# A change to a kernel

A Trainium2 kernel in raw Bass. Each change is traced through the code before it is run; then its result is given, and at the end why.

## The inputs

From the reference program:

~~~python
D_MODEL = 1024
BATCH = 1
SEQ = 256
DEPTH = 1
A_HEADS = 8
A_HEAD_DIM = 64
A_WIDTH = A_HEADS * A_HEAD_DIM
MOBA_BLOCK = 256
MOBA_TOPK = 3
MOBA_Q_CHUNK = 32
B_HEADS = 8
B_NOPE = 64
B_ROPE = 32
B_V = 64
B_WIDTH = B_HEADS * B_V
Q_LORA = 256
KV_LORA = 128
MLA_Q_BLOCK = 128
PEER_HEADS = 8
PEER_NKEYS = 128
PEER_EXPERTS = PEER_NKEYS * PEER_NKEYS
PEER_HALF = 128
PEER_QDIM = 2 * PEER_HALF
PEER_TOPK = 16
PEER_TOKEN_CHUNK = 128
ROPE_THETA = 10000.0
RMS_EPS = 1e-6
IN_WIDTHS = (A_WIDTH, A_WIDTH, A_WIDTH, Q_LORA, KV_LORA, B_ROPE, D_MODEL, D_MODEL)
IN_TOTAL = 3 * A_WIDTH + Q_LORA + KV_LORA + B_ROPE + 2 * D_MODEL
DEPTH_2 = 2
PLE_DIM = 256
N_EVEN = (DEPTH_2 + 1) // 2
N_ODD = DEPTH_2 // 2
A_WIDTH_2 = D_MODEL // 2
A_GROUPS = 4
A_GROUP_DIM = A_WIDTH_2 // A_GROUPS
A_CHUNK = 128
B_HEADS_2 = 4
B_HEAD_DIM = (D_MODEL // 2) // B_HEADS_2
B_WIDTH_2 = B_HEADS_2 * B_HEAD_DIM
B_CONV = 4
B_CHUNK = 64
C_HEADS = 8
C_HEAD_DIM = D_MODEL // (2 * C_HEADS)
Q_BLOCK = 128
def setup_inputs(seed=0):
    out = dict(first_inputs(seed))
    for name, value in second_inputs(seed + 1).items():
        if name != "x":
            out[name + "_2"] = value
    return out
def setup_inputs(seed=0):
    import zlib
    import numpy as np
    out = dict(_drawn_inputs(seed))
    spreads = {}
    factors = {'mix_norm_g': 7.725,
     'q_norm_g': 8.0,
     'kv_norm_g': 8.0,
     'ffn_norm_g': 26.08,
     'gmlp_v_gain_2': 3.643,
     'gdn_a_log_2': 3.092,
     'attn_q_gain_2': 2.991,
     'attn_k_gain_2': 3.301,
     'diff_lambda_2': 5.582,
     'ln_ple_2': 5.002}
    for name, (base, spread) in spreads.items():
        noise = np.random.default_rng([zlib.crc32(name.encode()), seed]).standard_normal(out[name].shape)
        drawn = base * np.exp(spread * noise) if base else spread * noise
        out[name] = __import__('jax').numpy.asarray(drawn.astype(out[name].dtype))
    for name, factor in factors.items():
        out[name] = (out[name] * factor).astype(out[name].dtype)
    return out
~~~

## The kernel

This version passes the check below. Parts that the changes do not touch are left out, as marked.

~~~python
from contextlib import ExitStack
import math
import numpy as np
import concourse.bass as bass
from concourse import mybir
F32 = mybir.dt.float32
F32R = mybir.dt.float32r
BF16 = mybir.dt.bfloat16
FP16 = mybir.dt.float16
U32 = mybir.dt.uint32
I32 = mybir.dt.int32
ACT = mybir.ActivationFunctionType
ALU = mybir.AluOpType
AX_X = mybir.AxisListType.X
P = 128
SEQ, D = 256, 1024
NT = SEQ // P
# ... lines 18 to 21 left out
A_H, A_DH = 8, 64
B_H, B_NOPE, B_ROPE, B_V = 8, 64, 32, 64
B_DK = B_NOPE + B_ROPE
Q_LORA, KV_LORA = 256, 128
VC_W = 512 + Q_LORA + KV_LORA + B_ROPE
# ... lines 27 to 106 left out
PLAN, FIRST = chunk_plan()
# ... lines 108 to 118 left out
SOLVE = [
    ("a", "kbT", "kT", -1), ("aT", "kT", "kbT", -1),
    ("N2", "N1T", "N1", 1), ("N2T", "N1", "N1T", 1),
    ("Y+", "YT", "N2", 2), ("YT+", "N2", "YT", 2),
    ("N4", "N2T", "N2", 3), ("N4T", "N2", "N2T", 3),
    ("Y+", "YT", "N4", 6), ("YT+", "N4", "YT", 6),
    ("N8", "N4T", "N4", 7),
    ("Y+", "YT", "N8", 10), ("YT+", "N8", "YT", 10),
    ("P1", "L1T", "Y", 11),
    ("Y-", "YT", "P1", 13), ("YT-", "P1", "YT", 13),
    ("P2", "L2T", "Y", 14),
    ("YT-", "P2", "YT", 16),
    ("u", "YT", "VB", 17), ("wT", "KBE", "YT", 17), ("qkT", "kT", "qT", -1),
# ... lines 132 to 137 left out
def share(semaphore, signals):
    base, shared = 0, {}
    for name, count in signals:
        shared[name] = (semaphore, base)
        base += count
    return shared
SHARED = {
    **share("acc_read_dve", [("ev_" + g, 2 if g == "kvup" else 4) for g in (
        "qk", "vc", "qup", "kvup", "br_a", "br_b", "wout", "v", "out_e", "mlp0",
        "v1", "out_o", "mlp1")]),
    **share("raw_qk1", [("raw_q1", 4), ("raw_k1", 4)]),
# ... lines 149 to 166 stand in the diff
    **share("small_pool", [("rope_b", 2), ("rope_q", 1), ("l2_r", 1), ("vb", 1), ("zg", 1), ("v_mean", 1), ("kd", 1), ("v_r", 1),
                           ("gv", 1), ("dec_q", 1), ("o_r", 2),
                           ("o1_r", 4)]),
    **share("small_pe", [("gcT", 2), ("gcrow", 2), ("mix", 2)]),
}
def program(nc, ins, out):
    ctx = ExitStack()
    with ctx:
# ... lines 175 to 178 left out
        def sem(name):
            name = SHARED.get(name, (name, 0))[0]
            if name not in sems:
                sems[name] = ctx.enter_context(nc.semaphore(name))
            return sems[name]
        def upto(name, value):
            return value + SHARED.get(name, (name, 0))[1]
# ... lines 186 to 198 left out
        ident = small("ident", [P, P])
# ... lines 200 to 247 left out
        def big(name, kb, shape, dtype=F32):
            assert kb * KB + 4 * int(np.prod(shape[1:])) <= 128 * KB, name
            return at(name, BIG + int(kb * KB), shape, dtype)
# ... lines 251 to 253 left out
        QK = big("QK", 0, [P, NT, 16, 64])
        VC = big("VC", 8, [P, NT, VC_W])
        GA = big("GA", 16, [P, NT, D])
# ... lines 257 to 264 stand in the diff
        QTB = big("QTB", 64, [P, 2 * B_H, SEQ])
# ... lines 266 to 272 stand in the diff
        ang_k = big("ang_k", 118.75, [P, NT, 2, N_FREQ])
        CN = big("CN", 106, [P, NT, 384])
        mx = big("mx", 119.5, [P, 16, 2])
        sums = big("sums", 119.625, [P, 16, 2])
# ... lines 277 to 362 left out
        acc = [ctx.enter_context(nc.psum_tensor(f"acc{i}", [P, 512], F32)) for i in range(4)]
        col = [ctx.enter_context(nc.psum_tensor(f"col{i}", [P, 512], F32)) for i in range(2)]
        mb = [ctx.enter_context(nc.psum_tensor(f"mb{i}", [P, 512], F32)) for i in range(2)]
# ... lines 366 to 419 left out
        def acc_full(eng, g, bank):
            if bank < 3:
                eng.wait_ge(sem("acc_full"), 3 * GROUPS.index(g) + bank + 1)
# ... lines 423 to 427 left out
        def _(sp):
            sp.dma_start(X[:, 0, :], x_dram[:, 0, :]).then_inc(sem("x0_in"), 16)
            sp.dma_start(cols[:, :], ins["cols"]).then_inc(sem("cols_in"), 16)
            def load(j, src=None, i=0):
                s = j % RING
                use = j // RING + i
                if j >= RING:
                    sp.wait_ge(sem(f"hi{s}"), upto(f"hi{s}", use))
                    sp.wait_ge(sem(f"lo{s}"), upto(f"lo{s}", use))
# ... lines 437 to 442 left out
            while j < len(PLAN):
# ... lines 444 to 462 left out
                if j in LOOPS:
                    with sp.Fori(0, LOOPS[j]) as i:
                        for q in range(4):
                            name, kind, b = PLAN[j + q][:3]
                            n = i * (PLAN[j + 4 + q][2] - b) + b
                            src = ins[name][n] if kind == "col" else ins[name][bass.ds(n * P, P), :]
# ... lines 469 to 473 left out
            for b in range(4):
                t, c = b // 2, slice((b % 2) * 512, (b % 2 + 1) * 512)
# ... lines 476 to 480 left out
        def _(pe):
            mm = nc.tensor.matmul
            def chunk_in(j, i=0):
# ... lines 484 to 490 stand in the diff
                if by_half:
                    turns = [(t, n) for n in range(2) for t in order]
# ... lines 493 to 500 stand in the diff
                        pe.wait_ge(sem(freed), upto(freed, freed_at(t, n)))
                    mm(o, hi(t), w_hi[:, s, a:b], start=first, stop=False)
                    mm(o, hi(t), w_lo[:, s, a:b], start=False, stop=False)
                    m = mm(o, lo(t), w_hi[:, s, a:b], start=False, stop=last)
                    if last and i < 3:
                        m.then_inc(sem("acc_full"), 1)
                m.then_inc(sem(f"used{s}"), 1)
            def row_group(g, freed, hi=None, lo=None, blocks=None, norm=None, before=None,
                          stream=None, last_by_half=False, **chunk):
                j0 = FIRST[g]
                hi = hi or (lambda k: lambda t: hT_hi[:, k, t * P:(t + 1) * P])
                lo = lo or (lambda k: lambda t: hT_lo[:, k, t * P:(t + 1) * P])
                count = last_of[g] - j0 + 1
                for k in range(count):
                    b = k if blocks is None else blocks[k]
                    if norm is not None:
                        block_in(norm, k)
                    if stream and b % 2 == 0:
                        pe.wait_ge(sem(stream + "_E"), upto(stream + "_E", b // 2 + 1))
                    if before and k in before[::2]:
                        before[before.index(k) + 1]()
                    row_chunk(j0 + k, 0, hi(b), lo(b), k == 0, k == count - 1, freed,
                              by_half=last_by_half and k == count - 1, **chunk)
            def col_chunk(j, i, bank, norm=None, hi=hT_hi, lo=hT_lo):
# ... lines 525 to 528 left out
                o = col[bank][:, 0:SEQ]
# ... lines 530 to 551 left out
            def fills(name, banks, n0=0):
                for b, parts in enumerate(banks):
                    if b + n0 >= 2:
                        pe.wait_ge(sem(name + "_E"), upto(name + "_E", b + n0 - 1))
                    for c, src in parts:
                        rows_, n = src.shape[1], src.shape[0]
                        m = pe.transpose(mb[b % 2][0:rows_, c:c + n], src, ident[:, :])
                    m.then_inc(sem(name + "_T"), 1)
            pe.wait_ge(sem("ident"), 2)
            for _ in range(WARM):
                mm(acc[3][:, 0:P], ident[:, :], ident[:, :], start=True, stop=True)
# ... lines 563 to 567 left out
            row_group("qk", None, norm=T_START)
            row_group("vc", "ev_qk")
            def a_maps():
                pe.wait_ge(sem("rope_a"), upto("rope_a", 1))
                fills("qa", [[(kk * SEQ + t * P, QR[:, t, 2 * (2 * b + kk):2 * (2 * b + kk) + 2, :]
                               .rearrange("p h d -> p (h d)")) for kk in range(2) for t in range(NT)]
                             for b in range(4)])
            def c_maps():
                pe.wait_ge(sem("qa_E"), upto("qa_E", 4))
                pe.wait_ge(sem("cn"), upto("cn", 1))
                fills("c", [[(kk * SEQ + t * P, CN[:, t, k * P:(k + 1) * P])
                             for kk, k in enumerate(ks) for t in range(NT)] for ks in ((0, 1), (2,))])
            row_group("ga", "ev_vc", before=(2, a_maps, 6, c_maps))
            pe.wait_ge(sem("cT"), upto("cT", 3))
            def from_c(base):
                return (lambda k: lambda t: cT_hi[:, base + k, t * P:(t + 1) * P],
                        lambda k: lambda t: cT_lo[:, base + k, t * P:(t + 1) * P])
            row_group("qup", "ev_ga", *from_c(0))
            def qk_of(u):
                if u < A_H:
# ... lines 588 to 602 stand in the diff
                for c in range(3):
                    m = pe.transpose(mb[u % 2][:, c * P:(c + 1) * P], probs[:, c * P:(c + 1) * P],
                                     ident[:, :])
                m.then_inc(sem(done), 1)
            def values(u, pt, v, o, done):
# ... lines 608 to 624 stand in the diff
                    pe.wait_ge(sem("rope_q"), upto("rope_q", 1))
                if b == 4:
                    pe.wait_ge(sem("rope_b"), upto("rope_b", 2))
                for kk in range(2):
                    for t in range(NT):
                        m = pe.transpose(
# ... lines 631 to 644 stand in the diff
                if u == 0:
                    pe.wait_ge(sem("kv_act"), 2)
                if kk == 0:
                    chunk_in(j)
                w = slice(kk * 512, kk * 512 + 512)
                for t in range(NT):
                    if u == 8:
                        pe.wait_ge(sem("ev_gb"), upto("ev_gb", t + 1))
                    rows_ = slice(t * P, (t + 1) * P)
                    mm(acc[2 + t][:, :], hT_hi[:, k, rows_], w_hi[:, s, w], start=u % 8 == 0, stop=False)
                    mm(acc[2 + t][:, :], hT_hi[:, k, rows_], w_lo[:, s, w], start=False, stop=False)
                    m = mm(acc[2 + t][:, :], hT_lo[:, k, rows_], w_hi[:, s, w], start=False,
                           stop=u % 8 == 7)
                    if u % 8 == 7 and t == 0:
# ... lines 659 to 699 stand in the diff
            fills("m", merged[0:2])
            def second_merged():
                pe.wait_ge(sem("ev_br_b"), upto("ev_br_b", 4))
                fills("m", merged[2:4], n0=2)
            row_group("wout", "ev_br_b", stream="m", before=(2, second_merged),
                      freed_at=lambda t, n: 2 * n + t + 1)
# ... lines 706 to 719 left out
            for n in range(16):
                if n == 2:
                    for t in range(NT):
                        have_rstd(pe, R_QUERY, t)
                        m = mm(acc[2][:, t * P:(t + 1) * P],
                               rstd[:, t:t + 1].to_broadcast([P, P]), ident[:, :],
# ... lines 726 to 729 left out
                col_chunk(FIRST["query"] + n, 0, n % 2, norm=T_QUERY if n == 0 else None,
                          hi=hq_hi, lo=hq_lo)
                if n in (5, 8, 12):
                    key_scores((5, 8, 12).index(n))
            def u_chunk(q, r):
# ... lines 735 to 742 left out
                for k in range(KD):
                    mm(both, wh[:, k, :], hT[:, :, k, :], start=k == 0, stop=k == KD - 1,
                       skip_group_check=True)
# ... lines 746 to 758 left out
            def v_round(r, first=False, last=False):
                for q in range(4):
                    n = r * 4 + q
                    hi, lo = (W0_hi, W0_lo) if first and q < 2 else (W_hi, W_lo)
# ... lines 763 to 779 left out
            for n in range(LOOPED, HALF):
                if n == HALF - 2:
                    pe.wait_ge(sem("sc"), 8)
                    pe.wait_ge(sem("picks"), upto("picks", 1))
# ... lines 784 to 788 left out
            pe.wait_ge(sem("pk_E"), upto("pk_E", 2))
# ... lines 790 to 1025 left out
            def values_w(n, k):
                j, kk = FIRST["v1"] + 4 * n + k // 2, k % 2
# ... lines 1028 to 1050 left out
            def scores1(w):
# ... lines 1052 to 1056 left out
                mm(col[w % 2][:, P:3 * P], q[:, P:2 * P], k, start=True, stop=True).then_inc(
# ... lines 1058 to 1147 left out
        def _(act):
            f = nc.scalar.activation
            counts = {}
            def then(ins, name):
                counts[name] = counts.get(name, 0) + 1
                ins.then_inc(sem(name), 1)
                act.wait_ge(sem(name), upto(name, counts[name]))
            def split(j, i=0):
# ... lines 1156 to 1160 left out
                f(w_hi[:, s, 0:w], w_raw[:, s, 0:w], ACT.Copy).then_inc(sem(f"hi{s}"), 1)
            done = [0]
# ... lines 1163 to 1173 left out
            def turned(turn, dst=hT_hi, behind=()):
                for k in range(KD):
                    if k % 2 == 0:
                        act.wait_ge(sem("xnT"), 4 * (turn - (turn > T_EXPERTS)) + k // 2 + 1)
                    f(dst[:, k, :], banks_of(turn)[k // 2][:, (k % 2) * SEQ:(k % 2 + 1) * SEQ],
                      ACT.Copy, scale=gain_of(turn, k)).then_inc(sem("hT_hi"), 1)
# ... lines 1180 to 1190 left out
            def stream_hi(name, fills=range(4)):
                for b in fills:
                    act.wait_ge(sem(name + "_T"), upto(name + "_T", b + 1))
                    f(hT_hi[:, 2 * b:2 * b + 2, :].rearrange("p k s -> p (k s)"), mb[b % 2][:, :],
                      ACT.Copy).then_inc(sem(name + "_H"), 1)
# ... lines 1196 to 1201 left out
            for t in range(NT):
                act.wait_ge(sem("x1_in" if t else "x0_in"), 16)
                for h in range(2):
                    c = slice(h * 512, (h + 1) * 512)
# ... lines 1206 to 1208 left out
            act.wait_ge(sem("angles"), upto("angles", 1))
# ... lines 1210 to 1213 left out
            for t in range(NT):
                then(f(junk[:, 0, 0:Q_LORA], VC[:, t, 512:512 + Q_LORA], ACT.Square,
                       accum_out=stat[:, t:t + 1]), "css")
                then(f(junk[:, 0, 0:KV_LORA], VC[:, t, 768:768 + KV_LORA], ACT.Square,
# ... lines 1218 to 1223 left out
            for b in range(4):
                act.wait_ge(sem("qa_T"), upto("qa_T", b + 1))
                f(QTA[:, 2 * b:2 * b + 2, :].rearrange("p a s -> p (a s)"), mb[b % 2][:, :],
                  ACT.Copy, scale=-A_DH ** -0.5 if b < 2 else 1.0).then_inc(sem("qa_E"), 1)
            split_to(FIRST["qup"] + 2)
            f(warm, epsc, ACT.Sigmoid)
            split_to(FIRST["qup"] + 3)
            evacuate("ga", halves(GA), ACT.Sigmoid, "ev_ga", R_START)
            split_to(FIRST["gb"] + 1)
# ... lines 1233 to 1240 stand in the diff
                        act.wait_ge(sem("gb_full"), half + 1)
                    else:
                        used(act, FIRST["gb"] + 4 * half + 3)
                    f(GB[:, t, half * 512:(half + 1) * 512], acc[2 + t][:, :], ACT.Copy,
                      scale=rstd[:, t:t + 1]).then_inc(sem("ev_gb"), 1)
            for u in range(A_H + B_H):
                act.wait_ge(sem("masked"), u + 1)
                if u >= 2:
                    act.wait_ge(sem("pT"), upto("pT", u - 1))
                f(Pr[:, u % 2, 0:P], Sm[:, u % 2, 0:P], ACT.Exp, bias=mx[:, u, 0:1], scale=-1.0,
                  accum_out=sums[:, u, 0:1]).then_inc(sem("exp0"), 1)
                f(Pr[:, u % 2, P:3 * P], Sm[:, u % 2, P:3 * P], ACT.Exp, bias=mx[:, u, 1:2],
                  scale=-1.0, accum_out=sums[:, u, 1:2]).then_inc(sem("exp"), 1)
                if u == 1:
                    for n in range(2):
                        acc_full(act, "kvup", 2 + n)
                        kv = acc[2 + n][:, :].rearrange("p (h d) -> p h d", h=4)
                        f(KF[:, 1, 4 * n:4 * n + 4, 0:B_NOPE], kv[:, :, 0:B_NOPE], ACT.Copy)
                        f(VB[:, 1, 4 * n:4 * n + 4, :], kv[:, :, B_NOPE:], ACT.Copy).then_inc(
                            sem("kv_act"), 1)
                if u:
                    copy_probs(u, PT, "pT", "pv", u - 1, "pT_E")
                if u == 1:
                    split_to(FIRST["gb"] + 4)
                if u >= 3 and u % 2:
# ... lines 1266 to 1280 stand in the diff
            split_to(FIRST["wout"] + 4)
            stream_hi("m")
            split_to(FIRST["query"] + 3)
# ... lines 1284 to 1286 left out
            def key_scores(b):
                for t in range(NT):
                    act.wait_ge(sem("scT"), 2 * b + t + 1)
                    f(SC[:, t, 4 * b:4 * b + 4, :].rearrange("p a n -> p (a n)"), mb[t][:, :],
                      ACT.Copy, scale=rstd[:, t:t + 1]).then_inc(sem("sc"), 1)
            for n in range(16):
                if n == 3:
                    for k in range(KD):
                        if k % 2 == 0:
                            act.wait_ge(sem("fullT"), k + 2)
                        f(hT_hi[:, k, :], block_of(T_EXPERTS, k), ACT.Copy).then_inc(
# ... lines 1298 to 1302 left out
                f(QPT[:, n, :], col[n % 2][:, 0:SEQ], ACT.Copy).then_inc(sem("qp"), 1)
# ... lines 1304 to 1315 left out
            def keep_gates(s):
# ... lines 1317 to 1320 left out
                f(act_e[:, known:NKEYS, tok], gate[:, known:NKEYS, :], ACT.Copy).then_inc(
# ... lines 1322 to 1339 left out
            for n in range(LOOPED - 4, HALF):
                if n == HALF - 6:
                    act.wait_ge(sem("best"), upto("best", 1))
# ... lines 1343 to 1347 left out
            act.wait_ge(sem("pk_E"), upto("pk_E", 2))
# ... lines 1349 to 1357 left out
            def first_hi(q):
                f(W0_hi[:, q, :], act_e[:, q, :], ACT.Copy).then_inc(sem("W_hi"), 1)
# ... lines 1360 to 1364 left out
            def gated_hi(r, q):
# ... lines 1366 to 1369 left out
                f(W_hi[:, q, :], act_e[:, c, :], ACT.Copy).then_inc(sem("W_hi"), 1)
# ... lines 1371 to 1442 left out
            def odd_maps(ns):
                for n in ns:
                    act.wait_ge(sem("fT_T"), upto("fT_T", n + 1))
                    f(fT[:, n % 4, n // 4, :, :].rearrange("p h d -> p (h d)"), mb[1][:, :],
                      ACT.Copy).then_inc(sem("fT_A"), 1)
# ... lines 1448 to 1476 left out
            for s, (result, _, _, _) in enumerate(SOLVE):
# ... lines 1478 to 1483 left out
                for t in range(NT):
                    if result in PLAIN:
                        n = NT * s + t
                        act.wait_ge(sem("sv"), n + 1)
                        f(plain[result][:, t, :, :].rearrange("p h f -> p (h f)"),
                          solve_banks[n % 6][:, :], ACT.Copy).then_inc(sem("sv_A"), 1)
# ... lines 1490 to 1496 left out
            def delta_hi(t):
                act.wait_ge(sem("oc_T"), upto("oc_T", 3 + t))
                f(hT_hi[:, 4:8, t * P:(t + 1) * P], mb[t][:, :].rearrange("p (k s) -> p k s", k=4),
                  ACT.Copy).then_inc(sem("oc_H"), 1)
# ... lines 1501 to 1506 left out
            def mlp(layer):
                j0 = FIRST[f"mlp{layer}"]
                f0 = layer * D_FF // P
                def relu2(blk, j, i, s):
# ... lines 1511 to 1513 left out
                    f(H_r[:, s, :], col[s][:, 0:SEQ], ACT.Relu).then_inc(sem("relu"), 1)
# ... lines 1515 to 1568 left out
            for b in range(4):
                act.wait_ge(sem("qm_T"), upto("qm_T", b + 1))
                f(QKT[:, 2 * b:2 * b + 2, :].rearrange("p a s -> p (a s)"), mb[b % 2][:, :],
                  ACT.Copy).then_inc(sem("qm_E"), 1)
# ... lines 1573 to 1582 left out
            def o1_hi(b, bank):
                act.wait_ge(sem("o1_T"), b + 1)
                f(hT_hi[:, 2 * b:2 * b + 2, :].rearrange("p k s -> p (k s)"), bank[:, :],
                  ACT.Copy).then_inc(sem("o1_H"), 1)
# ... lines 1587 to 1615 left out
        def _(pool):
            g = nc.gpsimd
            counts = {}
            def then(ins, name):
                counts[name] = counts.get(name, 0) + 1
                ins.then_inc(sem(name), 1)
                pool.wait_ge(sem(name), upto(name, counts[name]))
# ... lines 1623 to 1635 left out
            def rest(j, i=0):
                s = j % RING
                pool.wait_ge(sem(f"hi{s}"), upto(f"hi{s}", j // RING + 1 + i))
# ... lines 1639 to 1641 left out
                g.tensor_tensor(w_lo[:, s, 0:w], w_raw[:, s, 0:w], w_hi[:, s, 0:w].bitcast(F32),
                                ALU.subtract).then_inc(sem(f"lo{s}"), 1)
# ... lines 1644 to 1692 left out
            def rotate_key():
                pool.wait_ge(sem("ev_vc"), upto("ev_vc", 4))
                pool.wait_ge(sem("rope_a"), upto("rope_a", 1))
# ... lines 1696 to 1703 left out
                g.tensor_tensor(rk[4], rk[0], rk[1], ALU.subtract).then_inc(sem("rope_k"), 1)
# ... lines 1705 to 1710 left out
            def rotate_queries():
# ... lines 1712 to 1721 left out
                g.tensor_tensor(x1, rq[0], rq[1], ALU.subtract).then_inc(sem("rope_p"), 1)
# ... lines 1723 to 1829 left out
        def _(dve):
            v = nc.vector
            counts = {}
            def then(ins, name="dve"):
                counts[name] = counts.get(name, 0) + 1
                ins.then_inc(sem(name), 1)
                dve.wait_ge(sem(name), upto(name, counts[name]))
            def go(ins, name="dve"):
                counts[name] = counts.get(name, 0) + 1
                ins.then_inc(sem(name), 1)
            def over(ap, shape, axis):
                return ap.unsqueeze(axis).to_broadcast(shape)
# ... lines 1842 to 1848 left out
            def turned(turn, hi=hT_hi, lo=hT_lo, behind=()):
                for k in range(KD):
                    if k % 2 == 0:
                        dve.wait_ge(sem("hT_hi"), KD * turn + k + 2)
                    v.scalar_tensor_tensor(
# ... lines 1854 to 1856 left out
                        op0=ALU.mult, op1=ALU.subtract).then_inc(sem("hT"), 1)
                    if k in behind:
                        early_lo(behind.index(k))
            def stream_T(name, fills=range(4)):
                for b in fills:
                    dve.wait_ge(sem(name + "_H"), upto(name + "_H", b + 1))
                    k = slice(2 * b, 2 * b + 2)
                    v.tensor_tensor(hT_lo[:, k, :].rearrange("p k s -> p (k s)"), mb[b % 2][:, :],
                                    hT_hi[:, k, :].bitcast(F32).rearrange("p k s -> p (k s)"),
                                    ALU.subtract).then_inc(sem(name + "_E"), 1)
# ... lines 1867 to 1900 left out
            def early_lo(j):
                s, w = j % RING, PLAN[j][4]
                dve.wait_ge(sem(f"hi{s}"), upto(f"hi{s}", j // RING + 1))
                if j >= RING:
                    used(dve, j - RING)
                v.tensor_tensor(w_lo[:, s, 0:w], w_raw[:, s, 0:w], w_hi[:, s, 0:w].bitcast(F32),
                                ALU.subtract).then_inc(sem(f"lo{s}"), 1)
# ... lines 1908 to 1928 left out
            then(v.tensor_scalar(a_flat, a_flat, 3.1415925, -3.1415925, ALU.min, ALU.max), "angles")
# ... lines 1930 to 1933 left out
            def rotate(part, op, name):
# ... lines 1935 to 1938 left out
                for t in range(NT):
                    go(v.tensor_tensor(QR[:, t, :, lo_], QK[:, t, :, lo_], cos[t], ALU.mult))
                    go(v.tensor_tensor(held[t], QK[:, t, :, hi_], sin[t], ALU.mult))
# ... lines 1942 to 1949 left out
            rotate(0, ALU.subtract, "dve")
            dve.wait_ge(sem("rope_half"), 1)
            rotate(1, ALU.add, "rope_a")
            dve.wait_ge(sem("rope_half"), 2)
            evac("vc", lambda t, n: VC[:, t, 512 * n:(512, VC_W)[n]], R_START)
            dve.wait_ge(sem("crms"), upto("crms", 2))
            then(v.reciprocal(stat[:, 8:12], stat[:, 4:8]))
            for t in range(NT):
                for m, (a, b) in enumerate(((0, Q_LORA), (Q_LORA, Q_LORA + KV_LORA))):
                    i = v.tensor_scalar(CN[:, t, a:b], VC[:, t, 512 + a:512 + b],
                                        stat[:, 8 + 2 * m + t:9 + 2 * m + t], None, ALU.mult)
                    then(i, "cn" if (t, m) == (1, 1) else "dve")
            for k in range(3):
                dve.wait_ge(sem("c_T"), upto("c_T", k // 2 + 1))
                hi_lo_gain(cT_hi[:, k, :], cT_lo[:, k, :],
                           mb[k // 2][:, (k % 2) * SEQ:(k % 2 + 1) * SEQ],
                           cols[:, C_QN + k:C_QN + k + 1], "cT")
            evac("qup", lambda t, n: QB[:, t, 4 * n:4 * n + 4, :].rearrange("p h d -> p (h d)"))
            def masked(dst, src, mask, low, name):
                for t, (a, b) in enumerate(((0, P), (P, 3 * P))):
# ... lines 1970 to 1986 stand in the diff
                masked(Sm[:, u % 2, :], col[u % 2], causal, mx[:, u, :], "masked")
                if u == 1:
                    for n in range(2):
                        acc_full(dve, "kvup", n)
                        kv = acc[n][:, :].rearrange("p (h d) -> p h d", h=4)
# ... lines 1992 to 1999 stand in the diff
                    heads_ = QTB[0:B_DK, 2 * b:2 * b + 2, :].rearrange("p a s -> p (a s)")
                    turned_ = mb[(u + 1) % 2][0:B_DK, :]
                    if b < 4:
# ... lines 2003 to 2017 stand in the diff
            halves = [(t, n) for n in range(2) for t in range(NT)]
            gated = {}
            def merge_gate(i):
                t, n = halves[i]
                if i < 3:
                    acc_full(dve, "br_b", i)
                else:
                    used(dve, last_of["br_b"])
# ... lines 2026 to 2028 left out
                go(v.tensor_tensor(a[:, :], a[:, :], GB[:, t, n * 512:(n + 1) * 512], ALU.mult))
                gated[i] = counts["dve"]
            def merge_add(i):
                t, n = halves[i]
                c = slice(n * 512, (n + 1) * 512)
# ... lines 2034 to 2042 left out
            stream_T("m", (0,))
            merge_add(2)
            stream_T("m", (1,))
# ... lines 2046 to 2058 left out
            for k in range(KD):
                if k % 2 == 0:
                    dve.wait_ge(sem("hT_hi"), KD * T_EXPERTS + k + 2)
                v.tensor_tensor(hT_lo[:, k, :], block_of(T_EXPERTS, k),
                                hT_hi[:, k, :].bitcast(F32), ALU.subtract).then_inc(sem("hT"), 1)
# ... lines 2064 to 2139 left out
            then(v.tensor_tensor(bv, bv, over(stat[:, 16:32], [P, 16, TOPK], 2), ALU.mult), "picks")
# ... lines 2141 to 2146 left out
            then(v.tensor_copy(i1T[:, :], mb[0][:, SEQ:2 * SEQ]), "pk_E")
            dve.wait_ge(sem("pk_T"), upto("pk_T", 2))
            then(v.tensor_copy(i2T[:, :], mb[1][:, 0:SEQ]), "pk_E")
# ... lines 2150 to 2183 left out
            def gated_lo(c, q, hi=W_hi, lo=W_lo):
                dve.wait_ge(sem("W_hi"), c + 1)
                v.tensor_tensor(lo[:, q, :], act_e[:, c, :], hi[:, q, :].bitcast(F32),
                                ALU.subtract).then_inc(sem("W_lo"), 1)
# ... lines 2188 to 2208 left out
            def weight_lo(j, i):
                s = j % RING
                dve.wait_ge(sem(f"hi{s}"), upto(f"hi{s}", j // RING + 1 + i))
                used(dve, j - RING, i)
                v.tensor_tensor(w_lo[:, s, :], w_raw[:, s, :], w_hi[:, s, :].bitcast(F32),
                                ALU.subtract).then_inc(sem(f"lo{s}"), 1)
# ... lines 2215 to 2385 left out
            def delta_lo(t):
                dve.wait_ge(sem("oc_H"), upto("oc_H", 3 + t))
                s = slice(t * P, (t + 1) * P)
                v.tensor_tensor(hT_lo[:, 4:8, s], mb[t][:, :].rearrange("p (k s) -> p k s", k=4),
                                hT_hi[:, 4:8, s].bitcast(F32), ALU.subtract).then_inc(
# ... lines 2391 to 2423 left out
            def mlp(layer):
                j0 = FIRST[f"mlp{layer}"]
                f0 = layer * D_FF // P
                def squares(blk, s):
# ... lines 2428 to 2430 left out
                    v.tensor_tensor(H_lo[:, s, :], H_q[s], H_hi[:, s, :].bitcast(F32),
                                    ALU.subtract).then_inc(sem("H"), 1)
# ... lines 2433 to 2531 left out
            def o1_lo(b, bank):
                dve.wait_ge(sem("o1_H"), upto("o1_H", b + 1))
                k = slice(2 * b, 2 * b + 2)
                v.tensor_tensor(hT_lo[:, k, :].rearrange("p k s -> p (k s)"), bank[:, :],
                                hT_hi[:, k, :].bitcast(F32).rearrange("p k s -> p (k s)"),
                                ALU.subtract).then_inc(sem("o1_E"), 1)
# ... lines 2538 to 2580 left out
def kernel(**inputs):
# ... lines 2582 to 2634 left out
    ins = {k: nc.dram_tensor(f"in_{k}", x.shape, mybir.dt.from_np(x.dtype),
# ... lines 2636 to 2640 left out
~~~

## The check

Each version is built for the chip and then run in the instruction-level simulator with its race detector on. The run must end, and the outputs must be finite and agree with the reference within bounds. A version can fail by a data race, a semaphore race, a deadlock, NaN or inf, wrong values, a read of memory that it has not written, or a refusal by the build. The simulator fills memory that was never written with NaN and refuses most reads of bytes that still belong to an earlier tile.

## Change 1, to the kernel above

~~~diff
--- before.py
+++ after.py
@@ -149,18 +149,18 @@
     **share("acc_read_act", [("ev_ga", 4), ("ev_gb", 4), ("ev_zba", 2), ("ev_uv", 4), ("ev_gate0", 4),
                              ("ev_q1", 4), ("ev_k1", 4), ("ev_gate1", 4)]),
     **share("x_gated", [("x_ple0", 4), ("x_ple1", 4)]),
-    **share("filled", [("qa_T", 4), ("c_T", 2), ("pT", 16), ("y_T", 2), ("m_T", 4),
+    **share("filled", [("qa_T", 4), ("c_T", 2), ("pT", 16), ("m_T", 4),
                        ("pk_T", 2), ("tok_T", 6), ("fT_T", 8), ("oc_T", 4), ("qm_T", 4), ("km_T", 4),
                        ("aT", 8)]),
-    **share("fill_read_dve", [("qb_E", 8), ("yA_E", 2), ("y_E", 2), ("m_E", 4), ("pk_E", 2),
+    **share("fill_read_dve", [("qb_E", 8), ("m_E", 4), ("pk_E", 2),
                               ("tok_E", 6), ("fT_E", 4), ("oc_E", 4), ("km_E", 4), ("o1_E", 4)]),
     **share("fill_read_act", [("qa_E", 4), ("pT_E", 16), ("fT_A", 4), ("qm_E", 4)]),
-    **share("stream_hi", [("yA_H", 2), ("y_H", 2), ("m_H", 4), ("oc_H", 4), ("o1_H", 4)]),
+    **share("stream_hi", [("yA_H", 2), ("yB_H", 2), ("m_H", 4), ("oc_H", 4), ("o1_H", 4)]),
     **share("small_act", [("trig", 1), ("crms", 2), ("best_exp", 1), ("alog", 1), ("sp_exp", 1), ("beta", 1),
                           ("sp_ln", 1), ("l2_ss", 1), ("egc", 1), ("qd", 1),
                           ("kbe", 1), ("v_ss", 1), ("o_ss", 2),
                           ("lam_exp", 1), ("qk_root", 2), ("o1_ss", 4)]),
-    **share("small_dve", [("angles", 1), ("rope_a", 1), ("cn", 1), ("cT", 3), ("y", 4), ("best", 1), ("picks", 1),
+    **share("small_dve", [("angles", 1), ("rope_a", 1), ("cn", 1), ("cT", 3), ("best", 1), ("picks", 1),
                           ("x_final", 4), ("sp", 2), ("g_ready", 1), ("k_map", 1),
                           ("q_map", 1), ("kb_map", 1), ("kd_factor", 1), ("y0", 1), ("oc", 3), ("lam_dots", 2),
                           ("o1", 4)]),
@@ -257,8 +257,8 @@
         GB = big("GB", 24, [P, NT, D])
         QR = big("QR", 32, [P, NT, 16, 64])
         QTA = big("QTA", 40, [P, 8, SEQ])
-        yA_hi = big("yA_hi", 40, [P, 4, SEQ], F32R)
-        yA_lo = big("yA_lo", 44, [P, 4, SEQ], F32R)
+        yB_hi = big("yB_hi", 40, [P, 4, SEQ], F32R)
+        yB_lo = big("yB_lo", 44, [P, 4, SEQ], F32R)
         QB = big("QB", 48, [P, NT, B_H, B_DK])
         KF = big("KF", 54, [P, NT, B_H, B_DK])
         VB = big("VB", 60, [P, NT, B_H, B_V])
@@ -266,7 +266,8 @@
         Sm = big("Sm", 80, [P, 2, 3 * P])
         Pr = big("Pr", 83, [P, 2, 3 * P])
         PT = big("PT", 86, [P, 2, 3 * P])
-        Y = big("Y", 90, [P, 2, NT, 8, 64])
+        yA_hi = big("yA_hi", 90, [P, 4, SEQ], F32R)
+        yA_lo = big("yA_lo", 94, [P, 4, SEQ], F32R)
         rope_t = big("rope_t", 114, [P, NT, 16, 32])
         rope_u = big("rope_u", 109, [P, NT, 16, 32])
         ang = big("ang", 118, [P, NT, 2, N_FREQ])
@@ -484,7 +485,7 @@
                 pe.wait_ge(sem(f"hi{j % RING}"), upto(f"hi{j % RING}", j // RING + i + 1))
                 pe.wait_ge(sem(f"lo{j % RING}"), upto(f"lo{j % RING}", j // RING + i + 1))
             def row_chunk(j, i, hi, lo, first, last, freed=None, second_half=None, order=range(NT),
-                          t0_freed=None, by_half=False, freed_at=lambda t, n: 2 * t + n + 1):
+                          bank_free=None, by_half=False, freed_at=lambda t, n: 2 * t + n + 1):
                 s = j % RING
                 chunk_in(j, i)
                 turns = [(t, n) for t in order for n in range(2)]
@@ -493,8 +494,8 @@
                 for i, (t, n) in enumerate(turns):
                     if t and n == 0 and second_half:
                         second_half()
-                    if t == 0 and n == 0 and t0_freed:
-                        pe.wait_ge(sem(t0_freed[0]), upto(*t0_freed))
+                    if bank_free:
+                        bank_free(t, n)
                     a, b = splits_of(j)[n]
                     o = acc[2 * t + n][:, 0:b - a]
                     if first and freed:
@@ -588,15 +589,19 @@
                     r = slice(64 * (u % 2), 64 * (u % 2) + 64)
                     return QTA[r, u // 2, :], QTA[r, 4 + u // 2, :]
                 return QTB[0:B_DK, u - A_H, :], QTB[0:B_DK, u, :]
-            def scores(u):
-                if u >= 2:
-                    pe.wait_ge(sem("masked"), u - 1)
-                if u >= A_H and u % 2 == 0:
-                    pe.wait_ge(sem("qb_E"), upto("qb_E", u - A_H + 2))
-                q, k = qk_of(u)
-                mm(col[u % 2][:, 0:P], q[:, 0:P], k[:, 0:P], start=True, stop=True)
-                mm(col[u % 2][:, P:3 * P], q[:, P:2 * P], k, start=True, stop=True).then_inc(
-                    sem("scores"), 1)
+            def scores(*units):
+                for u in units:
+                    if u >= 2:
+                        pe.wait_ge(sem("masked"), u - 1)
+                    if u >= A_H and u % 2 == 0:
+                        pe.wait_ge(sem("qb_E"), upto("qb_E", u - A_H + 2))
+                for u in units:
+                    q, k = qk_of(u)
+                    mm(col[u % 2][:, 0:P], q[:, 0:P], k[:, 0:P], start=True, stop=True)
+                for u in units:
+                    q, k = qk_of(u)
+                    mm(col[u % 2][:, P:3 * P], q[:, P:2 * P], k, start=True, stop=True).then_inc(
+                        sem("scores"), 1)
             def causal_fills(u, probs, done, freed):
                 if u >= 2:
                     pe.wait_ge(sem(freed), upto(freed, u - 1))
@@ -608,17 +613,21 @@
                 mm(o(0), pt[:, 0:P], v(0), start=True, stop=True)
                 mm(o(1), pt[:, P:2 * P], v(0), start=True, stop=False)
                 mm(o(1), pt[:, 2 * P:3 * P], v(1), start=False, stop=True).then_inc(sem(done), 1)
-            def head_values(u):
-                pe.wait_ge(sem("pT_E"), upto("pT_E", u + 1))
-                if u == 0:
+            def pair_values(p):
+                b, kk = p % 4 // 2, p % 2
+                pe.wait_ge(sem("pT_E"), upto("pT_E", 2 * p + 2))
+                if p == 0:
                     pe.wait_ge(sem("ev_kvup"), upto("ev_kvup", 2))
-                if u == A_H:
-                    pe.wait_ge(sem("y"), upto("y", 2))
-                h = u % 8
-                v = ((lambda kt: VC[:, kt, h * 64:(h + 1) * 64]) if u < A_H else
-                     (lambda kt: VB[:, kt, h, :]))
-                values(u, PT[:, u % 2, :], v,
-                       lambda t: acc[t][:, h * 64:(h + 1) * 64], "pv")
+                if p >= 4 and kk == 0:
+                    pe.wait_ge(sem("yA_E"), b + 1)
+                for kt in range(NT):
+                    for hh in range(2):
+                        h = 2 * p % 8 + hh
+                        v = VC[:, kt, h * 64:(h + 1) * 64] if p < 4 else VB[:, kt, h, :]
+                        o = acc[b][64 * hh:64 * hh + 64, kk * SEQ + kt * P:(kk + 1) * SEQ]
+                        pt = PT[:, hh, 0:2 * P] if kt == 0 else PT[:, hh, 2 * P:3 * P]
+                        m = mm(o, v, pt, start=kt == 0, stop=kt == 1, skip_group_check=True)
+                m.then_inc(sem("pv"), 1)
             def b_map(u):
                 b = (u - 4) // 2 + 4 * (u % 2)
                 if b == 0:
@@ -631,14 +640,6 @@
                             mb[(u + 1) % 2][0:B_DK, kk * SEQ + t * P:kk * SEQ + (t + 1) * P],
                             (QB if b < 4 else KF)[:, t, 2 * (b % 4) + kk, :], ident[:, :])
                 m.then_inc(sem("qb_T"), 1)
-            def y_map(br, b, bank, done):
-                for kk in range(2):
-                    for t in range(NT):
-                        h = 2 * (2 * b + kk)
-                        m = pe.transpose(bank[:, kk * SEQ + t * P:kk * SEQ + (t + 1) * P],
-                                         Y[:, br, t, h:h + 2, :].rearrange("p h d -> p (h d)"),
-                                         ident[:, :])
-                m.then_inc(sem(done), 1)
             def gate_b(u):
                 j, kk = FIRST["gb"] + u // 2, u % 2
                 s, k = j % RING, 2 * (u // 2 % 4) + u % 2
@@ -659,41 +660,38 @@
                         m.then_inc(sem("gb_full"), 1)
                 if kk:
                     m.then_inc(sem(f"used{s}"), 1)
-            scores(0)
-            scores(1)
+            scores(0, 1)
             row_group("kvup", "ev_qup", *from_c(2))
             for u in range(A_H + B_H):
-                pe.wait_ge(sem("exp"), u + 1)
+                pe.wait_ge(sem("probs"), u + 1)
                 if 5 <= u <= 12:
                     pe.wait_ge(sem("qb_E"), upto("qb_E", u - 4))
-                if 13 <= u <= 14:
-                    pe.wait_ge(sem("yA_E"), upto("yA_E", u - 12))
                 causal_fills(u, Pr[:, u % 2, :], "pT", "pT_E")
-                if u + 2 < A_H + B_H:
+                if u + 2 < A_H:
+                    if u % 2 == 0:
+                        scores(u + 2, u + 3)
+                elif u + 2 < A_H + B_H:
                     scores(u + 2)
-                if u:
-                    head_values(u - 1)
+                if u and u % 2 == 0:
+                    pair_values(u // 2 - 1)
                 if 4 <= u <= 11:
+                    pe.wait_ge(sem("pT_E"), upto("pT_E", u))
                     b_map(u)
-                if 12 <= u <= 13:
-                    y_map(0, u - 12, mb[(u + 1) % 2], "yA_T")
                 gate_b(u)
-            head_values(A_H + B_H - 1)
-            def yb_maps():
-                pe.wait_ge(sem("y"), upto("y", 4))
-                for b in range(2):
-                    y_map(1, b, mb[b], "y_T")
-            pe.wait_ge(sem("yA_E"), upto("yA_E", 2))
+            pair_values(A_H - 1)
+            def after_gate_b(t, n):
+                if t:
+                    pe.wait_ge(sem("ev_gb"), upto("ev_gb", 3 + n))
+                else:
+                    pe.wait_ge(sem("yB_E"), n + 1)
+            def of(m):
+                return lambda k: lambda t: m[:, k, t * P:(t + 1) * P]
+            pe.wait_ge(sem("yA_E"), 2)
             for k in range(4):
-                if k == 0:
-                    pe.wait_ge(sem("ev_gb"), upto("ev_gb", 4))
-                if k == 2:
-                    yb_maps()
-                row_chunk(FIRST["br_a"] + k, 0, lambda t: yA_hi[:, k, t * P:(t + 1) * P],
-                          lambda t: yA_lo[:, k, t * P:(t + 1) * P], k == 0, k == 3,
+                row_chunk(FIRST["br_a"] + k, 0, of(yA_hi)(k), of(yA_lo)(k), k == 0, k == 3,
                           order=(1, 0) if k == 0 else range(NT),
-                          t0_freed=("y", 4) if k == 0 else None)
-            row_group("br_b", "ev_br_a", stream="y", last_by_half=True)
+                          bank_free=after_gate_b if k == 0 else None)
+            row_group("br_b", "ev_br_a", of(yB_hi), of(yB_lo), last_by_half=True)
             merged = [[(kk * SEQ + t * P, M[:, t, (2 * b + kk) * P:(2 * b + kk + 1) * P])
                        for kk in range(2) for t in range(NT)] for b in range(4)]
             pe.wait_ge(sem("ev_br_b"), upto("ev_br_b", 2))
@@ -1233,8 +1231,12 @@
             def copy_probs(u, dst, full, free, n, signal):
                 act.wait_ge(sem(full), upto(full, n + 1))
                 if n >= 2:
-                    act.wait_ge(sem(free), upto(free, n - 1))
+                    act.wait_ge(sem(free), n // 2)
                 f(dst[:, n % 2, :], mb[n % 2][:, 0:3 * P], ACT.Copy).then_inc(sem(signal), 1)
+            def heads_hi(m, b, name, pairs):
+                act.wait_ge(sem("pv"), pairs)
+                f(m[:, 2 * b:2 * b + 2, :].rearrange("p k s -> p (k s)"), acc[b][:, :],
+                  ACT.Copy).then_inc(sem(name), 1)
             def gate_b(half):
                 for t in range(NT):
                     if t == 0:
@@ -1266,15 +1268,14 @@
                     split_to(FIRST["gb"] + 4 + (u - 1) // 2)
                 if u == 8:
                     gate_b(0)
-                if 12 <= u <= 13:
-                    b = u - 12
-                    act.wait_ge(sem("yA_T"), b + 1)
-                    f(yA_hi[:, 2 * b:2 * b + 2, :].rearrange("p k s -> p (k s)"), mb[(u + 1) % 2][:, :],
-                      ACT.Copy).then_inc(sem("yA_H"), 1)
+                if u in (5, 9):
+                    heads_hi(yA_hi, (u - 5) // 4, "yA_H", (u - 1) // 2)
+                if u == 13:
+                    heads_hi(yB_hi, 0, "yB_H", 6)
             copy_probs(0, PT, "pT", "pv", A_H + B_H - 1, "pT_E")
             gate_b(1)
+            heads_hi(yB_hi, 1, "yB_H", 8)
             split_to(FIRST["br_a"] + 4)
-            stream_hi("y", range(2))
             split_to(FIRST["br_b"] + 4)
             for t in range(NT):
                 f(GB[:, t, :], GB[:, t, :], ACT.Sigmoid).then_inc(sem("gb_gate"), 1)
@@ -1970,17 +1971,25 @@
                     i = v.tensor_tensor_reduce(dst[:, a:b], src[:, a:b], mask[:, a:b], 1.0, -LOWEST,
                                                ALU.add, ALU.min, low[:, t:t + 1])
                 i.then_inc(sem(name), 1)
-            def branch_out(br):
-                dve.wait_ge(sem("exp"), 8 * br + 8)
-                then(v.reciprocal(sums[:, 8 * br:8 * br + 8, :], sums[:, 8 * br:8 * br + 8, :]))
-                dve.wait_ge(sem("pv"), 8 * br + 8)
-                for t in range(NT):
-                    then(v.tensor_tensor(Y[:, br, t, :, :],
-                                         acc[t][:, :].rearrange("p (h d) -> p h d", h=8),
-                                         over(sums[:, 8 * br:8 * br + 8, t], [P, 8, 64], 2),
-                                         ALU.mult), "y")
+            def normed(u):
+                dve.wait_ge(sem("exp"), u + 1)
+                then(v.reciprocal(sums[:, u, :], sums[:, u, :]))
+                for t, (a, b) in enumerate(((0, P), (P, 3 * P))):
+                    p = Pr[:, u % 2, a:b]
+                    i = v.tensor_scalar(p, p, sums[:, u, t:t + 1], None, ALU.mult)
+                    if t == 0:
+                        go(i)
+                i.then_inc(sem("probs"), 1)
+            def heads_lo(hi, lo, b, name, done):
+                dve.wait_ge(sem(name), upto(name, b + 1))
+                k = slice(2 * b, 2 * b + 2)
+                v.tensor_tensor(lo[:, k, :].rearrange("p k s -> p (k s)"), acc[b][:, :],
+                                hi[:, k, :].bitcast(F32).rearrange("p k s -> p (k s)"),
+                                ALU.subtract).then_inc(sem(done), 1)
             dve.wait_ge(sem("causal"), 3)
             for u in range(A_H + B_H):
+                if u:
+                    normed(u - 1)
                 dve.wait_ge(sem("scores"), u + 1)
                 if u >= 2:
                     dve.wait_ge(sem("exp"), u - 1)
@@ -1992,8 +2001,6 @@
                         then(v.tensor_copy(KF[:, 0, 4 * n:4 * n + 4, 0:B_NOPE], kv[:, :, 0:B_NOPE]))
                         then(v.tensor_copy(VB[:, 0, 4 * n:4 * n + 4, :], kv[:, :, B_NOPE:]),
                              "ev_kvup")
-                if u == A_H + 2:
-                    branch_out(0)
                 if 6 <= u <= 13:
                     b = (u - 6) // 2 + 4 * (u % 2)
                     dve.wait_ge(sem("qb_T"), u - 5)
@@ -2003,15 +2010,11 @@
                         then(v.tensor_scalar(heads_, turned_, -B_DK ** -0.5, None, ALU.mult), "qb_E")
                     else:
                         then(v.tensor_copy(heads_, turned_), "qb_E")
-                if 14 <= u <= 15:
-                    b = u - 14
-                    dve.wait_ge(sem("yA_H"), upto("yA_H", b + 1))
-                    v.tensor_tensor(
-                        yA_lo[:, 2 * b:2 * b + 2, :].rearrange("p k s -> p (k s)"), mb[(u + 1) % 2][:, :],
-                        yA_hi[:, 2 * b:2 * b + 2, :].bitcast(F32).rearrange("p k s -> p (k s)"),
-                        ALU.subtract).then_inc(sem("yA_E"), 1)
-            branch_out(1)
-            stream_T("y", range(2))
+                if u in (8, 12):
+                    heads_lo(yA_hi, yA_lo, (u - 8) // 4, "yA_H", "yA_E")
+            normed(A_H + B_H - 1)
+            for b in range(2):
+                heads_lo(yB_hi, yB_lo, b, "yB_H", "yB_E")
             for t, n, a in banks("br_a"):
                 c = slice(n * 512, (n + 1) * 512)
                 then(v.tensor_tensor(M[:, t, c], a[:, :], GA[:, t, c], ALU.mult), "ev_br_a")
~~~

### Trace

1. Hunks in order.
- SHARED: `y_T`, `y_E`, `y`, `y_H` go; `yA_E` leaves `fill_read_dve`; `yB_H` 2 joins `stream_hi`.
- Buffers: `yB_hi`/`yB_lo` at 40/44 KB over `QTA`; `yA_hi`/`yA_lo` at 90/94 KB, replacing `Y`.
- `row_chunk`: `t0_freed` becomes the callback `bank_free(t, n)`.
- `scores(*units)`: pairs interleaved over col[0] and col[1].
- `pair_values`: transposed output in acc[0], acc[1]; `y_map` goes.
- PE loop: waits on `probs`, an added `pT_E` wait, new br_a/br_b operands.
- ACT: `copy_probs` waits for `n // 2`; `heads_hi` is added.
- DVE: `normed` scales Pr in place; `heads_lo` replaces `branch_out` and the stream.

2. Shared bases. `m_T` now starts at 4+2+16=22 in `filled`, `m_E` at 8, `m_H` at 4, `best` at 1+1+1+3=6. Increments before them: pT 16 and no y fills; qb_E 8; yA_H at ACT u=5 and u=9, yB_H at u=13 and after the loop. All counts agree, each semaphore with one incrementing engine. Standalone names: `yA_T` goes; `yA_E`, `yB_E`, `probs` come, a net two. The total cannot be formed.

3. Value layout. PT chunks are (q0,k0), (q1,k0), (q1,k1). For kt=0, `PT[:, hh, 0:2P]` gives 256 query columns at kk*256. For kt=1, `PT[:, hh, 2P:3P]` goes to kk*256+128. Key tile 1 is needed only for query tile 1, so the sums are complete. Partition 64*hh+d and block 2b+kk give feature (2b+kk)*128+64hh+d, which is head 2p%8+hh. p=0 gives heads 0,1 in block 0; p=3 gives 6,7 in block 3; p=7 the same for branch B. This is the layout `of(m)` needs.

4. Does one start flag destroy another group? The Trainium skill's PSUM page states that first_mm clears bits over the bank and the written quadrants, leaving data. hh=0 writes partitions 0-63, hh=1 writes 64-127. In the order (kt0,h0),(kt0,h1),(kt1,h0),(kt1,h1) neither start clears the other's bits. The kk=1 start clears bits of finished kk=0 columns, whose data stays. Both are 128-row operands, so they differ in column tile only, and output partition 64 is a legal column tile. `skip_group_check=True` accompanies the columns that never see a stop.

5. Score pairs. u=0 reads rows 0-63 and u=1 rows 64-127: different row tiles, but col[0] and col[1] are different banks. The second start in a bank keeps the first columns' data. `scores(2, 3)` at PE u=0 needs masked 2; DVE u=1 supplies it after `normed(0)`, needing exp 1 and scores 2, both available. `scores(4, 5)` at u=2 needs masked 4: DVE u=3, after exp 3, which ACT issues before its u=2 copy. `scores(6, 7)` at u=4 needs masked 6: DVE u=5, after exp 5; ACT u=4 is reached because its u=3 copy needs pv 1 from PE u=2. From u=6 one unit per turn covers 8 to 15. No unit is skipped.

6. `normed(u)`. `exp` is on the later of two ACT instructions; the Trainium skill's TensorE page calls the ACT queue strict FIFO, so the earlier Pr part and its sum precede it. The reciprocal is followed by a `dve` wait before its result becomes a scalar operand. The two scalings cover 0:P and P:3P; `probs` is on the second, behind the first on the strict FIFO Vector queue. Exact in-place operands have no shifted overlap. Can ACT overwrite Pr early? exp(u+2) waits pT u+1, fills(u) waits probs u+1. Ordered. The final `normed(A_H + B_H - 1)` makes probs 16.

7. PT reuse. Copy n=2 and n=3 wait pv 1, where pair 0 read both slots; n=4,5 wait pv 2; n=15 waits pv 7. For p, PE u=2p+2 waits pT_E 2p+2; ACT u=2p+2 makes it needing only pv p, from PE u=2p. The last pair waits pT_E 16, from the copy after the loop, which needs pv 7 from u=14. No cycle.

8. Would another caller of `copy_probs` be harmed by `n // 2`? Such a call is not printed. For n>=2 the new value never exceeds n-1, so it cannot block longer. A per-unit caller with fills(n) after values(n-2) on PE would still be ordered by its `full` wait. The printed lines show no failure.

9. mb banks. `b_map(u)` writes the bank of fills(u-1). The removed `head_values` carried the pT_E u wait; the new `pe.wait_ge(sem("pT_E"), upto("pT_E", u))` restores it. At u=5, ACT copies n=4 after pv 2, from PE u=4. At u=11, n=10 needs pv 5, from u=10. The next fills waits qb_E u-3, made at DVE u+2: for PE u=12, qb_E 8 is at DVE 13, which needs exp 13 and scores 14, the latter from PE u=11. The removed u=13,14 waits belonged to the removed `y_map`.

10. acc[0], acc[1]. Pair 0 waits ev_kvup 2, so both DVE evacuations are done. ACT u=5 reads acc[0] after pv 2, u=9 reads acc[1] after pv 4; DVE u=8 and u=12 follow on yA_H. Pair 4 (u=10) waits yA_E 1, pair 6 (u=14) yA_E 2. ACT u=13 reads acc[0] after pv 6; the last read of acc[1] is after pv 8. PE writes the other bank during each read. Do these ACT waits stall the producer? Pair 1 finishes at PE u=4, pair 3 at u=8, pair 5 at u=12, each needing only earlier ACT turns. Closed by these counts.

11. Branch products. For k=0 the order is t=1 first: acc[2] waits ev_gb 3, acc[3] ev_gb 4, matching `gate_b(1)`'s t=0 and t=1. Then acc[0] waits yB_E 1 and acc[1] yB_E 2. ACT's `gate_b(1)` needs PE u=15 only, and yB_H 2 needs pv 8, both before br_a. br_a operands are covered by yA_E 2, br_b's by yB_E 2 already awaited. The removed mb and hT traffic leaves `fills("m")` safe: the last mb reads are under pT_E 16.

12. Lifetimes. yB_hi is written at ACT u=13 after pv 6; QTA's last reader is `scores(6, 7)` at PE u=4. yA occupies exactly 90-98 KB, as `Y` did; PT ends at 89 KB. The bytes of `yA` are now read to the end of br_a and those of `yB` to the end of br_b, later than before, while `M` is written. M's address is left out, so that overlap is undecided; nothing printed shows one.

13. Operands of `heads_lo`: one PSUM input and one SBUF input, 512 contiguous columns, legal. `heads_hi` writes whole SBUF words from PSUM. Each y byte is written before its first read.

14. Weighing: no fault follows from the printed lines. The riskiest access is pair 4's overwrite of acc[0], closed by `pe.wait_ge(sem("yA_E"), b + 1)` after both readers. Residual risk is the unseen address of M and the semaphore total. The forecast is a pass.

Verdict before the run: it passes the check (chance of passing: 79 in 100).

### Result

The version passed the check. It also gave the right result on a Trainium2 chip.

## Why change 1 passed

A near version failed with a data race:

~~~text
PsumBankConflict: PSUM bank conflict (core 0): PE WRITE(mb0) and the earlier Activation READ(mb0) both use PSUM bank 6, partitions 0-31, and nothing orders them: the earlier instruction is Activation instruction #84 and engine PE is only synchronized with Activation instructions through #83.
Prior Instruction I-7638 : ACT Activation wait:S[pv]>=2 out=[dt.float32@PT_111_set:[[768, 128], [1, 384]]] in=[dt.float32@mb0_set:[[512, 128], [1, 384]], 0, 1, 0] func=ActivationFunctionType.Copy  update:S[fill_read_act]++1
[cut]
~~~

From that version to this one:

~~~diff
--- before.py
+++ after.py
@@ -676,4 +676,5 @@
                     pair_values(u // 2 - 1)
                 if 4 <= u <= 11:
+                    pe.wait_ge(sem("pT_E"), upto("pT_E", u))
                     b_map(u)
                 gate_b(u)
~~~

The easiest place to break is the bank that `b_map(u)` overwrites. It writes `mb[(u + 1) % 2]`, the bank in which `causal_fills(u - 1, ...)` left the probabilities that ACT copies to `PT`.

Before the change, `head_values(u - 1)` ran each turn and waited for `pT_E` up to u, so PE followed that copy. `pair_values(u // 2 - 1)` makes the same wait only for even u. At u = 5, 7, 9 and 11 only `pe.wait_ge(sem("pT_E"), upto("pT_E", u))` before `b_map(u)` remains.

The near version lacks that line. Its message shows PE writing `mb0` against an ACT Copy of `mb0` into `PT` with `wait:S[pv]>=2`. Since `copy_probs` waits for `n // 2`, n is 4 or 5, and bank 0 makes it n = 4. The write is therefore likely `b_map(5)`; the message does not print the PE instruction.

The deciding rule is in the Trainium skill's PSUM page: two engines must not touch one bank and quadrant at once, and the hardware does not arbitrate. The message applies it to bank 6, partitions 0-31. With the wait the simulator passed; the correct chip result is a separate run.

The trace in hindsight. Step 9 decided it: it saw that removing `head_values` took a `pT_E` wait away, named the line that restores it, and took u = 5 with copy n = 4 after pv 2, which is the copy in the message. It did not separate odd from even turns; on even turns `pair_values` already waits for `pT_E` u.

Step 14 ranked the overwrite of `acc[0]` as riskier; that closes by the `yA_E` wait.

Step 2's semaphore total, step 8's other callers of `copy_probs` and step 12's address of `M` rested on left-out lines. The pass shows that none of them breaks this version.

To carry over. When per-turn work on PE is merged into work every second turn, list the waits the old call made each turn, and check on the skipped turns every later write to a PSUM bank that relied on them.
